# A change to a kernel

A Trainium2 kernel in raw Bass. Each change is traced through the code before it is run; then its result is given, and at the end why.

## The inputs

From the reference program:

~~~python
D_MODEL = 1024
BATCH = 1
SEQ = 256
DEPTH = 2
ATT_HEAD_DIM = D_MODEL // 16
FOX_HEADS = 4
MLSTM_HEADS = 4
MLSTM_HEAD_DIM = D_MODEL // 8
MOBA_HEADS = 4
FOX_W = FOX_HEADS * ATT_HEAD_DIM
MLSTM_W = MLSTM_HEADS * MLSTM_HEAD_DIM
MOBA_W = MOBA_HEADS * ATT_HEAD_DIM
MIX_W = FOX_W + MLSTM_W + MOBA_W
IN_SPLITS = [FOX_W, FOX_W, FOX_W, FOX_HEADS,
             MLSTM_W, MLSTM_W, MLSTM_W, MLSTM_HEADS, MLSTM_HEADS, MLSTM_W,
             MOBA_W, MOBA_W, MOBA_W]
IN_W = sum(IN_SPLITS)
ROPE_DIM = ATT_HEAD_DIM // 4
ROPE_THETA = 500000.0
Q_BLOCK = 128
MLSTM_CHUNK = 128
CONV_WIDTH = 4
MOBA_BLOCK = 256
MOBA_TOPK = 3
N_GROUPS = 4
EXPERTS_PER_GROUP = 8
N_EXPERTS = N_GROUPS * EXPERTS_PER_GROUP
EXPERT_TOPK = 2
D_EXPERT = 512
MOE_BLOCK = 128
ALPHA = (2 * DEPTH) ** 0.25
BETA = (8 * DEPTH) ** -0.25
EPS = 1e-5
kernel_name = 'hymba_fox_mlstm_moba_hmoe_deepnorm'
_drawn_inputs = setup_inputs
def setup_inputs(seed: int = 0) -> dict:
    key = jax.random.key(seed)
    ks = jax.random.split(key, 24)
    nrm = lambda k, shape, scale: jax.random.normal(k, shape, jnp.float32) * scale
    L, D = DEPTH, D_MODEL
    return {
        'x': nrm(ks[0], (BATCH, SEQ, D), 1.0),
        'positions': jnp.broadcast_to(jnp.arange(SEQ, dtype=jnp.int32)[None, :], (BATCH, SEQ)),
        'w_in': nrm(ks[1], (L, D, IN_W), D ** -0.5),
        'b_fox_f': 1.0 + nrm(ks[2], (L, FOX_HEADS), 0.1),
        'b_mlstm_i': nrm(ks[3], (L, MLSTM_HEADS), 0.1),
        'b_mlstm_f': 3.0 + nrm(ks[4], (L, MLSTM_HEADS), 0.5),
        'conv_w': nrm(ks[5], (L, CONV_WIDTH, 2 * MLSTM_W), CONV_WIDTH ** -0.5),
        'g_fox': 1.0 + nrm(ks[6], (L, FOX_W), 0.1),
        'g_mlstm': 1.0 + nrm(ks[7], (L, MLSTM_W), 0.1),
        'g_moba': 1.0 + nrm(ks[8], (L, MOBA_W), 0.1),
        'w_out': nrm(ks[9], (L, MIX_W, D), MIX_W ** -0.5 * BETA),
        'ln1_g': 1.0 + nrm(ks[10], (L, D), 0.1),
        'ln1_b': nrm(ks[11], (L, D), 0.02),
        'w_grp': nrm(ks[12], (L, D, N_GROUPS), D ** -0.5),
        'b_grp': nrm(ks[13], (L, N_GROUPS), 0.01),
        'w_exp_router': nrm(ks[14], (L, D, N_GROUPS, EXPERTS_PER_GROUP), D ** -0.5),
        'b_exp_router': nrm(ks[15], (L, N_GROUPS, EXPERTS_PER_GROUP), 0.01),
        'w_gate': nrm(ks[16], (L, N_EXPERTS, D, D_EXPERT), D ** -0.5),
        'w_up': nrm(ks[17], (L, N_EXPERTS, D, D_EXPERT), D ** -0.5),
        'w_down': nrm(ks[18], (L, N_EXPERTS, D_EXPERT, D), D_EXPERT ** -0.5 * BETA),
        'ln2_g': 1.0 + nrm(ks[19], (L, D), 0.1),
        'ln2_b': nrm(ks[20], (L, D), 0.02),
    }
def setup_inputs(seed=0):
    import zlib
    import numpy as np
    out = dict(_drawn_inputs(seed))
    spreads = {}
    factors = {'b_fox_f': 3.953, 'b_mlstm_i': 64.0, 'b_grp': 39.542, 'b_exp_router': 15.067}
    for name, (base, spread) in spreads.items():
        noise = np.random.default_rng([zlib.crc32(name.encode()), seed]).standard_normal(out[name].shape)
        drawn = base * np.exp(spread * noise) if base else spread * noise
        out[name] = jnp.asarray(drawn.astype(out[name].dtype))
    for name, factor in factors.items():
        out[name] = (out[name] * factor).astype(out[name].dtype)
    return out
~~~

## The kernel

This version passes the check below. Parts that the changes do not touch are left out, as marked.

~~~python
from contextlib import ExitStack
import math
import concourse.bass as bass
from concourse import mybir
ALU = mybir.AluOpType
ACT = mybir.ActivationFunctionType
F32 = mybir.dt.float32
BF16 = mybir.dt.bfloat16
I32 = mybir.dt.int32
AXX = mybir.AxisListType.X
P = 128
SEQ, D, DEPTH = 256, 1024, 2
TT = SEQ // P
KT = D // P
FH, FD = 4, 64
MH, MD = 4, 128
CONV = 4
ROPE_HALF = 8
NG, EG, NE, DE = 4, 8, 32, 512
# ... lines 20 to 25 stand in the diff
BIG = 1e30
# ... lines 27 to 33 stand in the diff
ACT_READ = [1, 2, 3, 4, 4, 4, 5, 6]
PAR_DMAS = 15
GCOL, LN1, LN2, PRM = 32, 40, 56, 72
class Steps:
    def __init__(self, eng, sem, base):
        self.eng, self.sem, self.base, self.n = eng, sem, base, 0
    def __call__(self, ins):
        self.n += 1
        ins.then_inc(self.sem, 1)
        self.eng.wait_ge(self.sem, self.base + self.n)
# ... lines 44 to 53 left out
def load_at(i):
    r, what = divmod(i, 3)
    return ((r + 1, "gate"), (r, "down"), (r + 1, "up"))[what]
# ... lines 57 to 66 left out
        for part in range(4):
# ... lines 68 to 81 left out
def build(nc, A, out):
    ctx = ExitStack()
    with ctx:
        def sb(name, shape, dt=F32):
# ... lines 86 to 104 stand in the diff
        rowsel = sb("rowsel", [3 * 8, 8], BF16)
        ident = sb("ident", [P, P])
# ... lines 107 to 119 stand in the diff
        ge = sb("ge", [P, 2, KT])
        pos_i = sb("pos_i", [P, TT], I32)
# ... lines 122 to 124 left out
        kk = sb("kk", [P, TT, ROPE_HALF])
        ang_s = sb("ang_s", [P, TT, ROPE_HALF])
# ... lines 127 to 144 stand in the diff
        em = sb("em", [P, 4, 2])
        mhalf = sb("mhalf", [P, TT])
        ms = sb("ms", [P, TT, HEADS])
        bns = sb("bns", [P, TT, 2, 6])
# ... lines 149 to 155 stand in the diff
        d4 = sb("d4", [P, TT, NG])
# ... lines 157 to 216 stand in the diff
        consts_ready = sem("consts_ready")
# ... lines 218 to 226 left out
        proj = sem("proj")
# ... lines 228 to 235 left out
        p_tr, pt_ready, pv_done, o_read = sem("p_tr"), sem("pt_ready"), sem("pv_done"), sem("o_read")
        y_gated, squared, y_ready = sem("y_gated"), sem("squared"), sem("y_ready")
# ... lines 238 to 242 left out
        masks_ready, counts, cnt_ready = sem("masks_ready"), sem("counts"), sem("cnt_ready")
# ... lines 244 to 249 stand in the diff
        low_used, last_half = sem("low_used"), sem("last_half")
        combined, silued, h_ready, h_tr, hT_ready = sem("combined"), sem("silued"), sem("h_ready"), sem("h_tr"), sem("hT_ready")
        wt_ready, y_dve, y_act = sem("wt_ready"), sem("y_dve"), sem("y_act")
        acc_done = sem("acc_done")
        out_sem = sem("out_sem")
        dve_held, act_held, pe_held, pool_held = sem("dve_held"), sem("act_held"), sem("pe_held"), sem("pool_held")
        block = ctx.enter_context(nc.Block())
        def bc(ap, shape):
            return ap.to_broadcast(shape)
        def slot(s, n=CH):
            return ring[:, s, 0:KT * n].rearrange("p (k n) -> p k n", k=KT)
        @block.sync
        def _(sp):
            with nc.allow_non_contiguous_dma(reason="256 positions"):
                sp.dma_start(pos_i[:, :], A["positions"][0].rearrange("(t p) -> p t", p=P)).then_inc(pos_in, 16)
            sp.dma_start(x[:, :, :], A["x"][0].rearrange("(t p) d -> p t d", p=P)).then_inc(x_in, 16)
            def load_chunk(l, c):
                s = slot(SLOT_OF[c])
                if c >= 8:
                    src = A["w_out"][l].rearrange("(k p) n -> p k n", k=KT)[:, :, (c - 8) * CH:(c - 7) * CH]
                    sp.dma_start(s[:, :, :], src).then_inc(chunk_in[c], 16)
                    return
                at = 0
                for a, b in COLS[c]:
                    src = A["w_in"][l].rearrange("(k p) n -> p k n", k=KT)[:, :, a:b]
                    sp.dma_start(s[:, :, at:at + b - a], src).then_inc(chunk_in[c], 16)
                    at += b - a
            def load_pair(l, u, part, e):
                w = {"gate": "w_gate", "up": "w_up", "down": "w_down"}[part]
                for q in range(2):
                    rows = slice(e[q], e[q] + 1) if isinstance(e[q], int) else bass.ds(e[q], 1)
                    src = A[w][l].rearrange("e (p k) n -> e p (k n)", p=P)[rows]
# ... lines 282 to 291 stand in the diff
            sp.wait_ge(par_issued, 1)
            done = 0
# ... lines 294 to 333 stand in the diff
                sp.wait_ge(x_done[tt], 1)
                sp.dma_start(out[0].rearrange("(t p) d -> t p d", p=P)[tt], x[:, tt, :]).then_inc(out_sem, 16)
            sp.wait_ge(out_sem, 16 * TT)
        @block.gpsimd
        def _(pool):
# ... lines 339 to 344 left out
            st(g.affine_select(out=ident[:, :], in_=ident[:, :], compare_op=ALU.not_equal, fill=1.0,
                               base=0, pattern=[[-1, P]], channel_multiplier=1))
            g.tensor_copy(identb[:, :], ident[:, :]).then_inc(ident_ready, 1)
# ... lines 348 to 369 stand in the diff
            g.affine_select(out=tri65[:, 0:NE], in_=tri65[:, 0:NE], compare_op=ALU.is_gt, fill=0.0,
                            base=0, pattern=[[1, NE]], channel_multiplier=-1)
            for i in range(2):
                st(g.affine_select(out=rowsel[:, :], in_=rowsel[:, :], compare_op=ALU.not_equal, fill=1.0,
                                   base=-8 * i, pattern=[[-1, 8]], channel_multiplier=1))
            g.affine_select(out=rowsel[:, :], in_=rowsel[:, :], compare_op=ALU.not_equal, fill=1.0,
# ... lines 376 to 382 stand in the diff
                st = Steps(pool, pool_step, l * POOL_LAYER_STEPS)
                pool.wait_ge(read_dve, 7 * l + DVE_READ[2])
                pool.wait_ge(read_act, 6 * l + ACT_READ[2])
                for tt in range(TT):
                    u = bqk[:, tt, :].rearrange("p (h d) -> p h d", d=FD)
# ... lines 388 to 397 left out
                def powers(n, of, to):
                    pool.wait_ge(var_ready, 6 * l + n + 1)
                    g.tensor_tensor(to, of, bc(mhalf[:, 0:1], of.shape) if len(of.shape) == 2 else
                                    bc(mhalf[:, :].unsqueeze(2), of.shape), ALU.pow).then_inc(rstd_ready, 1)
                def pick(r, dynamic, only=range(2)):
# ... lines 403 to 406 left out
                    last.then_inc(xg_ready, 1)
                def pick_rows():
                    pool.wait_ge(windows_ready, l + 1)
                    pool.wait_ge(tail_zero, l + 1)
                    pool.wait_ge(xs_dve, KT // 2 * (l + 1))
                    pool.wait_ge(xs_act, KT // 2 * (l + 1))
                    pool.sem_inc(pool_held, 1)
                    pick(0, None, (1,))
# ... lines 415 to 423 stand in the diff
                            pool.sem_inc(pool_held, 1)
                            pick(b, r + b)
                powers(0, ms[:, :, 0:2 * FH], ms[:, :, 0:2 * FH])
                powers(1, ms[:, :, 2 * FH:HEADS], ms[:, :, 2 * FH:HEADS])
                for q in range(2):
# ... lines 429 to 434 stand in the diff
                        pick_rows()
# ... lines 436 to 439 left out
        def _(act):
# ... lines 441 to 453 left out
            for l in range(DEPTH):
                st = Steps(act, act_step, l * ACT_LAYER_STEPS)
                evac_tr(l, 0)
                with nc.allow_non_contiguous_dma(reason="small parameters"):
                    act.dma_start(prm[0:GCOL, :], A["conv_w"][bass.ds(l, 1)].rearrange("a j (c p) -> (a j c) p", p=P)).then_inc(par_in, 16)
                    for i, n in enumerate(("b_fox_f", "b_mlstm_i", "b_mlstm_f")):
                        act.dma_start(bias12[:, 4 * i:4 * i + 4], A[n][bass.ds(l, 1)].to_broadcast([P, 4])).then_inc(par_in, 16)
                    for n, lo, hi in (("g_fox", GCOL, GCOL + 2), ("g_mlstm", GCOL + 2, GCOL + 6), ("g_moba", GCOL + 6, LN1),
                                      ("ln1_g", LN1, LN1 + 8), ("ln1_b", LN1 + 8, LN2), ("ln2_g", LN2, LN2 + 8), ("ln2_b", LN2 + 8, PRM)):
                        act.dma_start(prm[lo:hi, :], A[n][bass.ds(l, 1)].rearrange("a (k p) -> (a k) p", p=P)).then_inc(par_in, 16)
                    for i, n in enumerate(("ln1_g", "ln1_b")):
                        act.dma_start(ge[:, i, :], A[n][bass.ds(l, 1)].rearrange("a (p k) -> (a p) k", k=KT)).then_inc(par_in, 16)
                    act.dma_start(rb36[:, 0:NG], A["b_grp"][bass.ds(l, 1)].to_broadcast([P, NG])).then_inc(par_in, 16)
                    act.dma_start(rb36[:, NG:36], A["b_exp_router"][bass.ds(l, 1)].rearrange("a g e -> a (g e)").to_broadcast([P, NE])).then_inc(par_in, 16)
                act.sem_inc(par_issued, 1)
# ... lines 469 to 528 left out
                for what, n, part in mixer_order():
# ... lines 530 to 537 left out
                    elif what == "ropek":
                        act.wait_ge(rope_tr, 2 * l + 2)
                        a.activation(kb[:, :, :].rearrange("p c t -> p (c t)"), ps[7][:, :], ACT.Copy).then_inc(kb_ready, 1)
# ... lines 541 to 545 left out
                last.then_inc(squared, 1)
# ... lines 547 to 564 left out
                for k in range(1, KT, 2):
                    act.wait_ge(gathered, KT * l + k + 1)
                    a.activation(xs[:, k, 0:2 * SEQ], ps[4 + k % 4][:, :], ACT.Identity, bias=ge[:, 1, k:k + 1],
# ... lines 568 to 575 stand in the diff
                act.wait_ge(rows_ps, 2 * l + 2)
                a.activation(wrow.rearrange("p k t -> p (k t)"), ps[7][:, :], ACT.Copy).then_inc(rows_act, 1)
                with act.Fori(0, pairs - 1) as i:
                    n = act.snap(done + i)
                    act.wait_ge(gate_used, n + 2)
                    act.wait_ge(h_ready, n + 1)
                    a.activation(sil, ps[4][:, :], ACT.Silu).then_inc(silued, 1)
                    act.wait_ge(down_used, n + 1)
                    a.activation(ym[:, CH:2 * CH], ps[7][:, :], ACT.Copy).then_inc(y_act, 1)
                end = act.snap(done + pairs)
                act.wait_ge(down_used, end)
                a.activation(ym[:, CH:2 * CH], ps[7][:, :], ACT.Copy).then_inc(y_act, 1)
# ... lines 588 to 590 left out
        def _(dve):
            d = nc.vector
            st = Steps(dve, dve_setup, 0)
            for i in range(2):
                d.memset(cw[:, LN2 + KT * i:LN2 + KT * (i + 1)], 1.0 - i).then_inc(ln_unit, 1)
# ... lines 596 to 624 left out
            for l in range(DEPTH):
# ... lines 626 to 778 left out
                def mixed(tt, half):
                    if tt == 0:
                        dve.wait_ge(mix_half, 2 * l + half + 1)
                    else:
                        dve.wait_ge(proj, NCHUNK * l + 9 + half)
# ... lines 784 to 789 left out
                d.tensor_tensor(d4[:, :, :], lg[:, :, 0:NG], bc(gmx[:, :, :], [P, TT, NG]), ALU.subtract).then_inc(gdiff, 1)
# ... lines 791 to 808 left out
                d.tensor_tensor(mall[:, :, :], oh[:, 0], oh[:, 1], ALU.add).then_inc(masks_ready, 1)
# ... lines 810 to 812 left out
                d.tensor_copy(cnts[:, :], cnt).then_inc(cnt_ready, 1)
                st(d.tensor_scalar(novt[:, :], cnt, float(SLOTS), None, ALU.is_gt))
                st(d.scalar_tensor_tensor(novt[:, :], cnt, 2.0 * SLOTS, novt[:, :], ALU.is_gt, ALU.add))
                d.scalar_tensor_tensor(novt[:, :], cnt, 3.0 * SLOTS, novt[:, :], ALU.is_gt, ALU.add).then_inc(novt_ready, 1)
                dve.wait_ge(starts_ps, l + 1)
# ... lines 818 to 824 stand in the diff
                for k in range(2):
                    last = d.tensor_tensor(sel[:, k], oh[:, k], dall[:, :, :], ALU.mult)
                st(last)
# ... lines 828 to 833 stand in the diff
                for tt in range(TT):
                    last = d.scalar_tensor_tensor(hot[:, tt, :], iota_f[:, :], dsort[:, 1, tt, :], hot[:, tt, :],
                                                  ALU.is_equal, ALU.add)
                last.then_inc(hot_ready, 1)
                def rows_in(k):
                    dve.wait_ge(gathered, KT * l + k + 1)
# ... lines 840 to 846 left out
                st(d.tensor_reduce(first[:, :, :, :], sel[:, :, :, :], AXX, ALU.add))
                rows_in(0)
                st(d.tensor_tensor(dst[:, :, :, :], dsort[:, :, :, :], first[:, :, :, :], ALU.subtract))
                for k in range(2):
# ... lines 851 to 857 stand in the diff
                    last = d.tensor_tensor(sel[:, k], oh[:, k], bc(base_e[:, :].unsqueeze(1), [P, TT, NE]), ALU.mult)
                st(last)
                st(d.tensor_reduce(first[:, :, :, :], sel[:, :, :, :], AXX, ALU.add))
# ... lines 861 to 867 left out
                st(d.tensor_tensor(wgt[:, 1], wgt[:, 0], ex[:, :, :], ALU.mult))
# ... lines 869 to 894 stand in the diff
                d.tensor_copy(pcur[:, :], pcol[:, :])
                dve.wait_ge(rows_ps, 2 * l + 1)
                d.tensor_copy(drow.rearrange("p k t -> p (k t)"), ps[6][:, :]).then_inc(rows_dve, 1)
                dve.wait_ge(rows_dve, l + 1)
# ... lines 899 to 906 stand in the diff
                    dve.wait_ge(up_used, n + 1)
                    dve.wait_ge(silued, n + 1)
                    d.tensor_tensor(hid, sil, ps[5][:, :], ALU.mult).then_inc(h_ready, 1)
                    dve.wait_ge(h_tr, n + 1)
                    d.tensor_copy(hT.rearrange("p k s -> p (k s)"), ps[5][:, :]).then_inc(hT_ready, 1)
# ... lines 912 to 914 left out
                    d.tensor_tensor(wt, wt, w2, ALU.add).then_inc(wt_ready, 1)
                    sp_(d.tensor_scalar(pcur[:, :], pcur[:, :], float(2 * SLOTS), None, ALU.add))
                    dve.wait_ge(low_used, n + 1)
                    d.tensor_copy(ym[:, 0:CH], ps[6][:, :]).then_inc(y_dve, 1)
                    assert sp_.n == DVE_PAIR_STEPS, sp_.n
                layer_norm(1, lambda tt, half: dve.wait_ge(acc_done, 4 * l + 2 * half + tt + 1))
                assert st.n == DVE_LAYER_STEPS, st.n
            dve.wait_ge(ln_in, 32)
            for tt in range(TT):
                dve.wait_ge(normed, 4 * DEPTH + tt + 1)
# ... lines 925 to 928 left out
        def _(pe):
# ... lines 930 to 946 left out
            for l in range(DEPTH):
# ... lines 948 to 1095 left out
                for tt in range(TT):
                    for k in range(KT):
                        last = t.matmul(ps[5][:, tt * 64:tt * 64 + NG + NE], xT[:, k, tt * P:(tt + 1) * P], wr[:, k, :],
                                        start=(k == 0), stop=(k == KT - 1))
                last.then_inc(logits, 1)
                residual(0)
                keep_warm(4, WARM_CHOOSE)
# ... lines 1103 to 1110 stand in the diff
                pe.wait_ge(novt_ready, l + 1)
                t.matmul(ps[7][:, 0:2 * NE + 1], novt[:, :], tri65[:, :], start=True, stop=True).then_inc(over_ps, 1)
# ... lines 1113 to 1115 left out
                for k in range(KT):
                    if k >= 4:
                        pe.wait_ge((xs_dve, xs_act)[k % 2], KT // 2 * l + k // 2 - 1)
# ... lines 1119 to 1121 left out
                    last.then_inc(gathered, 1)
# ... lines 1123 to 1128 left out
                def combine_last(n):
                    pe.wait_ge(wt_ready, n + l + 1)
                    for half, made in ((0, y_dve), (1, y_act)):
                        pe.wait_ge(made, n + l + 1)
                        for tt in range(TT):
# ... lines 1134 to 1145 stand in the diff
                    for f in range(FT):
                        last = t.transpose(ps[5][:, f * P:(f + 1) * P], hid[:, f:DE:FT], ident[:, :])
                    last.then_inc(h_tr, 1)
                def add_rows(n):
                    pe.wait_ge(y_dve, n + l + 1)
                    pe.wait_ge(y_act, n + l + 1)
                    pe.wait_ge(wt_ready, n + l + 1)
                    combine()
                def down(n, i, final=False):
                    pe.wait_ge(hT_ready, n + 1)
                    for half in range(2):
                        if half == 1 and final:
# ... lines 1158 to 1169 stand in the diff
                    pe.wait_ge(xg_ready, n + 2)
                    pe.wait_ge(silued, n + 1)
                    spread(4, i, rows).then_inc(gate_used, 1)
                    turn(n)
# ... lines 1174 to 1189 stand in the diff
                    for k in range(2):
                        for tt in range(TT):
# ... lines 1192 to 1218 stand in the diff
def kernel(**inputs):
# ... lines 1220 to 1233 left out
~~~

## The check

Each version is built for the chip and then run in the instruction-level simulator with its race detector on. The run must end, and the outputs must be finite and agree with the reference within bounds. A version can fail by a data race, a semaphore race, a deadlock, NaN or inf, wrong values, a read of memory that it has not written, or a refusal by the build. The simulator fills memory that was never written with NaN and refuses most reads of bytes that still belong to an earlier tile. The race detector takes semaphore waits and drains, with what follows from them, as order. Queue order serves between TensorE's matmuls and transposes, except in the row-tile case below; on another engine it does not order a compute instruction's write after an earlier compute instruction's read, whatever the distance. It also counts as data races, when nothing orders them, two engines on one PSUM bank and 32-partition quadrant, reads included; two matmuls from different row tiles of one tiling mode into one bank and quadrant; and two Pool instructions in which different Q7 cores both read or both write the same 16 partitions, the cores being counted from each operand's start partition. A wait on an engine's compute instruction covers its earlier compute instructions. Most reads of SBUF or PSUM bytes last written under another tensor's name are refused, padding included.

## Change 1, to the kernel above

~~~diff
--- before.py
+++ after.py
@@ -20,6 +20,8 @@
 FT = DE // P
 SLOTS = 64
 EXTRA = 8
+FIRST, BODY, UNITS = 5, 10, 5
+ENTRIES = NE + 2 * BODY
 WIDE = 2 * SEQ + SLOTS
 ALPHA = (2 * DEPTH) ** 0.25
 EPS = 1e-5
@@ -27,7 +29,8 @@
 CH = 512
 NCHUNK = 10
 HEADS = 2 * FH + MH
-SLOT_OF = [0, 1, 2, 3, 4, 5, 6, 7, 6, 7]
+SLOT_OF = [6, 7, 0, 1, 2, 3, 4, 5, 6, 7]
+GROUPS, DONE, PAIRS, FINAL = ENTRIES, ENTRIES + 1, ENTRIES + 2, ENTRIES + 3
 COLS = [[(0, 512)], [(512, 772), (2308, 2316)], [(2828, 3340)], [(3340, 3596)], [(772, 1284)],
         [(1284, 1796)], [(1796, 2308)], [(2316, 2828)]]
 DVE_READ = [1, 2, 3, 4, 5, 6, 7, 7]
@@ -86,19 +89,24 @@
             return ctx.enter_context(nc.sbuf_tensor(name, shape, dt))
         def sem(name):
             return ctx.enter_context(nc.semaphore(name))
-        ring = sb("ring", [P, 8, KT * CH])
+        ring = sb("ring", [P, 2 * UNITS, KT * CH])
         x = sb("xres", [P, TT, D])
-        arena = sb("arena", [P, 5120])
-        bufa = arena[:, 0:2048]
-        bufe = arena[:, 2048:3072]
+        xf = x[:, :, :].rearrange("p t d -> p (t d)")
+        arena = sb("arena", [P, KT * WIDE])
         bufb = sb("bufb", [P, 2048])
-        bufc = sb("bufc", [P, 2048])
-        bufd = sb("bufd", [P, 1024])
-        qf, kf, qb, kb = (arena[:, 3072 + 512 * i:3584 + 512 * i].rearrange("p (c t) -> p c t", c=FH // 2)
+        bufh = sb("bufh", [P, 1024])
+        bufr = sb("bufr", [P, 1024])
+        lent = ring[:, 8:10, :].rearrange("p s n -> p (s n)")
+        bufc = lent[:, 0:2048]
+        qf, kf, qb, kb = (lent[:, 2048 + 512 * i:2560 + 512 * i].rearrange("p (c t) -> p c t", c=FH // 2)
                           for i in range(4))
-        Pm = sb("Pm", [P, 2, 3 * P])
-        Wm = sb("Wm", [P, 3 * P])
-        catT = sb("catT", [3 * 8, SEQ], BF16)
+        bufe = lent[:, 4096:5120]
+        Pm = lent[:, 5120:5888].rearrange("p (b n) -> p b n", b=2)
+        Wm = lent[:, 5888:6272]
+        bufd = lent[:, 6272:7296]
+        junk = lent[:, 7296:7808].rearrange("p (i t d) -> p i t d", i=4, t=TT)
+        prm = lent[0:PRM, 7808:7936]
+        catT = lent[0:3 * 8, 7952:8080].bitcast(BF16)
         gate8 = sb("gate8", [P, TT, 8])
         rest8 = sb("rest8", [P, TT, 8])
         gpad = sb("gpad", [P, TT, 3 * 8], BF16)
@@ -107,13 +115,11 @@
         identb = sb("identb", [P, P], BF16)
         maskb = sb("maskb", [P, P], BF16)
         tri_incl = sb("tri_incl", [P, P])
-        tri_strict = sb("tri_strict", [P, P])
         alpha_i = sb("alpha_i", [P, P])
-        iota_f = sb("iota_f", [P, 2 * SEQ])
+        iota_e = sb("iota_e", [P, NE])
         desc = sb("desc", [P, NE])
         base_e = sb("base_e", [P, NE])
         tri65 = sb("tri65", [NE, 2 * NE + 1])
-        iot8 = sb("iot8", [1, EXTRA * NE])
         pcol_i = sb("pcol_i", [P, 1], I32)
         pcol = sb("pcol", [P, 1])
         ones = sb("ones", [P, 1])
@@ -127,18 +133,16 @@
         ang_c = sb("ang_c", [P, TT, ROPE_HALF])
         cos = sb("cos", [P, TT, ROPE_HALF])
         sin = sb("sin", [P, TT, ROPE_HALF])
-        prm = sb("prm", [PRM, P])
         cw = sb("cw", [P, PRM])
-        bias12 = sb("bias12", [P, 12])
+        bias12 = lent[:, 7936:7948]
         rb36 = sb("rb36", [P, 36])
-        wr = sb("wr", [P, KT, NG + NE])
-        junk = sb("junk", [P, 4, TT, FD])
+        wr = bufh[:, 0:KT * (NG + NE)].rearrange("p (k e) -> p k e", k=KT)
         junk_m = bufc[:, 0:1024].rearrange("p (t n) -> p t n", t=TT)
-        z12 = sb("z12", [P, TT, 12])
-        az = sb("az", [P, TT, 8])
-        mn = sb("mn", [P, TT, 8])
-        ls = sb("ls", [P, TT, 8])
-        bcum = sb("bcum", [P, TT, 4])
+        z12 = bufr[:, 716:740].rearrange("p (t n) -> p t n", t=TT)
+        az = bufr[:, 740:756].rearrange("p (t n) -> p t n", t=TT)
+        mn = bufr[:, 756:772].rearrange("p (t n) -> p t n", t=TT)
+        ls = bufr[:, 772:788].rearrange("p (t n) -> p t n", t=TT)
+        bcum = bufr[:, 788:796].rearrange("p (t n) -> p t n", t=TT)
         nmx = sb("nmx", [P, 4, 2])
         stat = sb("stat", [P, 4, 2])
         rinv = sb("rinv", [P, 4, 2])
@@ -149,7 +153,7 @@
         mv = sb("mv", [P, TT, 2])
         rstd = sb("rstd", [P, TT])
         nmr = sb("nmr", [P, TT])
-        lg = sb("lg", [P, TT, 36])
+        lg = bufr[:, 0:72].rearrange("p (t n) -> p t n", t=TT)
         r1 = sb("r1", [P, TT, 1])
         g4 = sb("g4", [P, TT, NG])
         e4 = sb("e4", [P, TT, NG])
@@ -157,60 +161,61 @@
         s4 = sb("s4", [P, TT, 1])
         gmx = sb("gmx", [P, TT, 1])
         v12 = sb("v12", [P, 2, TT, 1])
-        emk = sb("emk", [P, TT, NE])
-        eq = sb("eq", [P, TT, NE])
-        oh = sb("oh", [P, 2, TT, NE])
-        mall = sb("mall", [P, TT, NE])
+        emk = bufr[:, 72:136].rearrange("p (t n) -> p t n", t=TT)
+        eq = bufr[:, 136:200].rearrange("p (t n) -> p t n", t=TT)
+        oh = bufr[:, 328:456].rearrange("p (i t n) -> p i t n", i=2, t=TT)
+        mall = bufr[:, 200:264].rearrange("p (t n) -> p t n", t=TT)
         dd = sb("dd", [P, TT, 1])
         ex = sb("ex", [P, TT, 1])
         wgt = sb("wgt", [P, 2, TT, 1])
         dst = sb("dst", [P, 2, TT, 1])
-        novt = Wm[0:NE, 2 * P:3 * P]
-        cnts = Wm[0:NE, P:2 * P]
-        starts = sb("starts", [P, 3 * NE + 1])
-        delta = sb("delta", [P, NE])
-        dall = sb("dall", [P, TT, NE])
-        sel = sb("sel", [P, 2, TT, NE])
+        novt = bufb[0:NE, P:2 * P]
+        cnts = bufb[0:NE, 0:P]
+        starts = bufr[:, 584:681]
+        delta = bufr[:, 684:716]
+        dall = bufr[:, 264:328].rearrange("p (t n) -> p t n", t=TT)
+        sel = bufr[:, 456:584].rearrange("p (i t n) -> p i t n", i=2, t=TT)
         dsort = sb("dsort", [P, 2, TT, 1])
         first = sb("first", [P, 2, TT, 1])
         beyond = sb("beyond", [P, 2, TT, 1])
         wst = sb("wst", [1, NE])
         tabx = sb("tabx", [1, EXTRA])
-        tabw = sb("tabw", [1, NE + EXTRA + 1], I32)
+        tabw = sb("tabw", [1, ENTRIES + 1], I32)
         pcur = sb("pcur", [P, 1])
-        tabf = sb("tabf", [1, 48])
-        tabi = sb("tabi", [1, 48], I32)
+        tabf = sb("tabf", [1, ENTRIES + 4])
+        tabi = sb("tabi", [1, ENTRIES + 4], I32)
         total = sb("total", [1, 1])
-        xT = bufa[:, :].rearrange("p (k t) -> p k t", k=KT)
+        xT = arena[:, 0:2048].rearrange("p (k t) -> p k t", k=KT)
         y = x[:, :, :]
         lnp = ring[:, 0, 0:2 * D].rearrange("p (i n) -> p i n", i=2)
         v = bufb[:, :].rearrange("p (t n) -> p t n", t=TT)
         yT = bufb[:, :].rearrange("p (k t) -> p k t", k=KT)
         drow = bufb[:, 0:512].rearrange("p (k t) -> p k t", k=2)
         wrow = bufb[:, 512:1024].rearrange("p (k t) -> p k t", k=2)
-        sil = bufb[:, 1024:1536]
-        hid = bufb[:, 1536:2048]
+        sil = xf[:, 0:512]
+        hid = xf[:, 512:1024]
+        ym = xf[:, 1024:2048]
+        iota_f = bufb[:, 1024:1536]
+        iota_fi = bufb[:, 1536:2048].bitcast(I32)
         qkm = bufc[:, :].rearrange("p (c t) -> p c t", c=8)
-        hot = bufc[:, 0:1024].rearrange("p (t s) -> p t s", t=TT)
+        hot = bufh[:, 0:1024].rearrange("p (t s) -> p t s", t=TT)
         xs = arena[:, 0:KT * WIDE].rearrange("p (k s) -> p k s", k=KT)
         xg = [[piece.rearrange("p (k s) -> p k s", k=KT) for piece in two] for two in
-              ((bufc[:, 0:512], bufc[:, 512:1024]), (arena[:, 4608:5120], Pm.rearrange("p b n -> p (b n)")[:, 256:768]))]
-        ym = bufc[:, 1024:2048]
+              ((bufb[:, 1024:1536], bufb[:, 1536:2048]), (bufh[:, 0:512], bufh[:, 512:1024]))]
         sg = bufd[:, :].rearrange("p (t n) -> p t n", t=TT)
-        hT = bufd[:, 0:512].rearrange("p (k s) -> p k s", k=FT)
-        wt = bufd[:, 768:1024]
+        hT = bufr[:, 0:512].rearrange("p (k s) -> p k s", k=FT)
+        wt = bufr[:, 512:768]
+        w2 = bufr[:, 768:1024]
         bqk = bufd[:, :].rearrange("p (t n) -> p t n", t=TT)
         PT = bufe[:, 0:768].rearrange("p (b n) -> p b n", b=2)
         rt = bufe[:, 768:1024].rearrange("p (i h d) -> p i h d", i=4, h=8)
-        cmp8 = Wm[0:1, 0:EXTRA * NE].rearrange("p (b e) -> p b e", b=EXTRA)
-        iota_i = bufc[:, 0:2 * SEQ].bitcast(I32)
+        cmp8 = bufb[0:1, 2 * P:2 * P + EXTRA * NE].rearrange("p (b e) -> p b e", b=EXTRA)
+        iota_i = bufc[:, 0:NE].bitcast(I32)
         desc_i = bufc[:, 512:512 + NE].bitcast(I32)
-        iot8_i = bufc[0:1, 1024:1024 + EXTRA * NE].bitcast(I32)
-        w2 = Pm[:, 0, 0:SEQ]
         ps = [ctx.enter_context(nc.psum_tensor(f"ps{i}", [P, 512], F32)) for i in range(8)]
         x_in, pos_in = sem("x_in"), sem("pos_in")
         chunk_in = [sem(f"chunk_in{c}") for c in range(NCHUNK)]
-        expert_in = [sem(f"expert_in{u}") for u in range(4)]
+        expert_in = [sem(f"expert_in{u}") for u in range(UNITS)]
         par_issued = sem("par_issued")
         par_in, wr_in, ln_in, ln_unit = sem("par_in"), sem("wr_in"), sem("ln_in"), sem("ln_unit")
         inv_ready, ident_ready = sem("inv_ready"), sem("ident_ready")
@@ -244,6 +249,7 @@
         novt_ready, starts_ps, over_ps = sem("novt_ready"), sem("starts_ps"), sem("over_ps")
         dst_ready, rows_ps, rows_dve, rows_act = sem("dst_ready"), sem("rows_ps"), sem("rows_dve"), sem("rows_act")
         table_ready = sem("table_ready")
+        iota_int, iota_ready = sem("iota_int"), sem("iota_ready")
         windows_ready, hot_ready, tail_zero = sem("windows_ready"), sem("hot_ready"), sem("tail_zero")
         gathered, xs_dve, xs_act, xg_ready = sem("gathered"), sem("xs_dve"), sem("xs_act"), sem("xg_ready")
         gate_used, up_used, down_used = sem("gate_used"), sem("up_used"), sem("down_used")
@@ -282,10 +288,10 @@
                     sp.dma_start(ring[:, 2 * u + q, :],
                                  src.rearrange("a p n -> (a p) n")).then_inc(expert_in[u], 16)
             def load_last(l, e):
-                for half, landed in ((0, expert_in[3]), (1, last_half)):
+                for half, landed in ((0, expert_in[2]), (1, last_half)):
                     for q in range(2):
                         src = A["w_down"][l].rearrange("e (p f) n -> e p f n", p=P)[bass.ds(e[q], 1)]
-                        sp.dma_start(ring[:, 6 + q, :].rearrange("p (f n) -> p f n", f=FT)[:, :, half * CH:(half + 1) * CH],
+                        sp.dma_start(ring[:, 4 + q, :].rearrange("p (f n) -> p f n", f=FT)[:, :, half * CH:(half + 1) * CH],
                                      src.rearrange("a p f n -> (a p) f n")[:, :, half * CH:(half + 1) * CH]).then_inc(landed, 16)
             load_chunk(0, 0)
             load_chunk(0, 1)
@@ -294,40 +300,45 @@
             for l in range(DEPTH):
                 for c in range(0 if l else 2, 8):
                     if l > 0:
-                        used, n = ((gate_used, done), (down_used, done_but_1), (up_used, done), (down_used, done))[c // 2]
+                        used, n = ((up_used, done_but_1), (down_used, done_but_1), (up_used, done), (down_used, done))[c // 2]
                         sp.wait_ge(used, n)
                     load_chunk(l, c)
+                for c in (8, 9):
+                    sp.wait_ge(proj, NCHUNK * l + c - 7)
+                    load_chunk(l, c)
                 for u, (part, e) in enumerate((("gate", (0, 1)), ("up", (0, 1)), ("gate", (2, 3)))):
-                    sp.wait_ge(proj, NCHUNK * l + 2 * u + 2)
+                    sp.wait_ge(proj, NCHUNK * l + 2 * u + 4)
                     load_pair(l, u, part, e)
-                for c in (8, 9):
-                    sp.wait_ge(proj, NCHUNK * l + c - 1)
-                    load_chunk(l, c)
+                sp.wait_ge(squared, 9 * (l + 1))
+                sp.wait_ge(pv_done, HEADS * (l + 1))
+                load_pair(l, 4, "up", (2, 3))
                 sp.wait_ge(proj, NCHUNK * l + 10)
                 load_pair(l, 3, "down", (0, 1))
-                sp.wait_ge(table_ready, l + 1)
-                groups = sp.value_load(tabi[0:1, 40:41], min_val=NE // 8, max_val=(NE + EXTRA) // 8)
-                def load_group(r0, count):
-                    for i in range(3, 3 + count):
-                        r, part = load_at(i)
-                        if (i, count) == (9, 7):
-                            r, part = 3, "down"
+                def load_next(i, r0=None):
+                    r, part = load_at(i)
+                    e = (2 * r, 2 * r + 1)
+                    old, freed = load_at(i - UNITS) if i > 3 else (0, "gate")
+                    n = done + old + 1
+                    if r0 is not None:
                         e = [sp.value_load(tabi[0:1, bass.ds(2 * r0 + 2 * r + q, 1)], min_val=0, max_val=NE - 1)
                              for q in range(2)]
-                        before, freed = load_at(i - 4) if i > 3 else (0, "up")
-                        sp.wait_ge({"gate": gate_used, "up": up_used, "down": down_used}[freed], done + r0 + before + 1)
-                        if (i, count) == (9, 7):
-                            load_last(l, e)
-                        else:
-                            load_pair(l, (i + 2) % 4, part, e)
-                sp.wait_ge(gate_used, done + 1)
-                load_pair(l, 0, "up", (2, 3))
-                with sp.Fori(0, groups - 1) as i:
-                    load_group(4 * i, 12)
-                last = sp.value_load(tabi[0:1, 43:44], min_val=NE // 2 - 4, max_val=(NE + EXTRA) // 2 - 4)
-                load_group(last, 7)
-                done_but_1, done = sp.snap(done + last + 3), sp.snap(done + last + 4)
-            sp.wait_ge(gate_used, done)
+                        n = n + r0
+                    sp.wait_ge({"gate": gate_used, "up": up_used, "down": down_used}[freed], n)
+                    load_pair(l, (i + 2) % UNITS, part, e)
+                for i in range(3, 3 * FIRST):
+                    load_next(i)
+                sp.wait_ge(table_ready, l + 1)
+                groups = sp.value_load(tabi[0:1, GROUPS:GROUPS + 1], min_val=1, max_val=2)
+                with sp.Fori(0, groups) as i:
+                    r0 = sp.snap(BODY * i)
+                    for i in range(3 * FIRST, 3 * (FIRST + BODY)):
+                        load_next(i, r0)
+                final = sp.value_load(tabi[0:1, FINAL:FINAL + 1], min_val=FIRST + BODY - 1, max_val=FIRST + 2 * BODY - 1)
+                e = [sp.value_load(tabi[0:1, bass.ds(2 * final + (2 + q), 1)], min_val=0, max_val=NE - 1) for q in range(2)]
+                sp.wait_ge(down_used, done + final)
+                load_last(l, e)
+                done_but_1, done = sp.snap(done + final + 1), sp.snap(done + final + 2)
+            sp.wait_ge(down_used, done_but_1)
             for i, name in enumerate(("ln2_g", "ln2_b")):
                 sp.dma_start(lnp[:, i, :], A[name][DEPTH - 1:DEPTH].to_broadcast([P, D])).then_inc(ln_in, 16)
             for tt in range(TT):
@@ -348,22 +359,19 @@
             g.memset(mhalf[:, :], -0.5).then_inc(normed, 1)
             g.memset(ones[:, :], 1.0).then_inc(normed, 1)
             g.memset(tri_incl[:, :], 1.0)
-            g.memset(tri_strict[:, :], 1.0)
+            g.memset(tabw[:, :], 0.0)
+            g.memset(tabf[:, :], float(NE - 1))
             g.memset(maskb[:, :], 0.0)
             g.memset(tri65[:, :], 1.0)
             g.memset(rowsel[:, :], 0.0)
             g.memset(total[:, :], 0.0)
-            g.iota(iota_i[:, :], pattern=[[1, 2 * SEQ]], base=0, channel_multiplier=0)
+            g.iota(iota_i[:, :], pattern=[[1, NE]], base=0, channel_multiplier=0)
             g.iota(desc_i[:, :], pattern=[[-1, NE]], base=NE, channel_multiplier=0)
-            g.iota(iot8_i[:, :], pattern=[[1, EXTRA], [0, NE]], base=0, channel_multiplier=0)
-            st(g.iota(pcol_i[:, :], pattern=[[0, 1]], base=0, channel_multiplier=1))
-            g.tensor_copy(iota_f[:, :], iota_i[:, :])
+            st(g.iota(pcol_i[:, :], pattern=[[0, 1]], base=1, channel_multiplier=1))
+            g.tensor_copy(iota_e[:, :], iota_i[:, :])
             g.tensor_copy(desc[:, :], desc_i[:, :])
-            g.tensor_copy(iot8[:, :], iot8_i[:, :])
             g.tensor_copy(pcol[:, :], pcol_i[:, :])
             g.affine_select(out=tri_incl[:, :], in_=tri_incl[:, :], compare_op=ALU.is_ge, fill=0.0,
-                            base=0, pattern=[[1, P]], channel_multiplier=-1)
-            g.affine_select(out=tri_strict[:, :], in_=tri_strict[:, :], compare_op=ALU.is_gt, fill=0.0,
                             base=0, pattern=[[1, P]], channel_multiplier=-1)
             g.affine_select(out=maskb[:, :], in_=maskb[:, :], compare_op=ALU.is_ge, fill=-BIG,
                             base=0, pattern=[[-1, P]], channel_multiplier=1)
@@ -376,7 +384,7 @@
                             base=-16, pattern=[[-1, 8]], channel_multiplier=1)
             st(g.affine_select(out=tri65[:, NE:2 * NE], in_=tri65[:, NE:2 * NE], compare_op=ALU.is_ge, fill=0.0,
                                base=0, pattern=[[1, NE]], channel_multiplier=-1))
-            g.tensor_scalar(base_e[:, :], iota_f[:, 0:NE], float(SLOTS), None, ALU.mult)
+            g.tensor_scalar(base_e[:, :], iota_e[:, :], float(SLOTS), None, ALU.mult)
             g.tensor_scalar(alpha_i[:, :], ident[:, :], ALPHA, None, ALU.mult).then_inc(consts_ready, 1)
             pool.wait_ge(trig, 2)
             for l in range(DEPTH):
@@ -415,9 +423,9 @@
                     pick(1, None)
                     pool.wait_ge(table_ready, l + 1)
                     pool.sem_inc(pool_held, 1)
-                    groups = pool.value_load(tabi[0:1, 40:41], min_val=NE // 8, max_val=(NE + EXTRA) // 8)
-                    done = pool.value_load(tabi[0:1, 41:42], min_val=0, max_val=DEPTH * (NE + EXTRA) // 2)
-                    with pool.Fori(0, 2 * groups - 1) as i:
+                    groups = pool.value_load(tabi[0:1, GROUPS:GROUPS + 1], min_val=1, max_val=2)
+                    done = pool.value_load(tabi[0:1, DONE:DONE + 1], min_val=0, max_val=DEPTH * ENTRIES // 2)
+                    with pool.Fori(0, FIRST * groups + 2) as i:
                         r = pool.snap(2 * i + 2)
                         for b in range(2):
                             pool.wait_ge(up_used, done + 2 * i + (b + 1))
@@ -429,6 +437,10 @@
                     for tt in range(TT):
                         powers(2 + 2 * q + tt, mv[:, tt, 1:2], rstd[:, tt:tt + 1])
                     if q == 0:
+                        pool.wait_ge(proj, NCHUNK * (l + 1))
+                        g.iota(iota_fi, pattern=[[1, 2 * SEQ]], base=1, channel_multiplier=0).then_inc(iota_int, 1)
+                        pool.wait_ge(iota_int, l + 1)
+                        g.tensor_copy(iota_f, iota_fi).then_inc(iota_ready, 1)
                         pool.wait_ge(gathered, KT * l + 1)
                         pool.sem_inc(pool_held, 1)
                         g.memset(xs[:, :, 2 * SEQ:WIDE], 0.0).then_inc(tail_zero, 1)
@@ -568,8 +580,8 @@
                                  scale=ge[:, 0, k:k + 1]).then_inc(xs_act, 1)
                 act.wait_ge(table_ready, l + 1)
                 act.sem_inc(act_held, 1)
-                pairs = act.value_load(tabi[0:1, 42:43], min_val=NE // 2, max_val=(NE + EXTRA) // 2)
-                done = act.value_load(tabi[0:1, 41:42], min_val=0, max_val=DEPTH * (NE + EXTRA) // 2)
+                pairs = act.value_load(tabi[0:1, PAIRS:PAIRS + 1], min_val=NE // 2, max_val=ENTRIES // 2)
+                done = act.value_load(tabi[0:1, DONE:DONE + 1], min_val=0, max_val=DEPTH * ENTRIES // 2)
                 first_pair = act.snap(done + 1)
                 act.wait_ge(gate_used, first_pair)
                 a.activation(sil, ps[4][:, :], ACT.Silu).then_inc(silued, 1)
@@ -818,7 +830,7 @@
                 rank = ps[5][:, 0:TT * NE].rearrange("p (t e) -> p t e", t=TT)
                 def by_choice(of):
                     return of.unsqueeze(1).unsqueeze(1).to_broadcast([P, 2, TT, NE])
-                d.tensor_copy(tabw[:, NE + EXTRA:NE + EXTRA + 1], total[:, :])
+                d.tensor_copy(tabw[:, ENTRIES:ENTRIES + 1], total[:, :])
                 d.tensor_copy(tabw[:, 0:NE], ps[6][0:1, 0:NE]).then_inc(windows_ready, 1)
                 st(d.tensor_copy(starts[:, 0:NE], ps[6][:, 0:NE]))
                 st(d.tensor_tensor(dall[:, :, :], rank, bc(starts[:, 0:NE].unsqueeze(1), [P, TT, NE]), ALU.add))
@@ -828,6 +840,7 @@
                 st(d.tensor_reduce(dsort[:, :, :, :], sel[:, :, :, :], AXX, ALU.add))
                 dve.wait_ge(over_ps, l + 1)
                 d.tensor_copy(starts[:, NE:3 * NE + 1], ps[7][:, 0:2 * NE + 1])
+                dve.wait_ge(iota_ready, l + 1)
                 for tt in range(TT):
                     last = d.tensor_scalar(hot[:, tt, :], iota_f[:, :], dsort[:, 0, tt, :], None, ALU.is_equal)
                 st(last)
@@ -851,7 +864,7 @@
                     last = d.tensor_tensor(sel[:, k], oh[:, k], bc(delta[:, :].unsqueeze(1), [P, TT, NE]), ALU.mult)
                 st(last)
                 st(d.tensor_reduce(beyond[:, :, :, :], sel[:, :, :, :], AXX, ALU.add))
-                st(d.scalar_tensor_tensor(beyond[:, :, :, :], dst[:, :, :, :], float(SLOTS), beyond[:, :, :, :], ALU.is_ge, ALU.mult))
+                st(d.scalar_tensor_tensor(beyond[:, :, :, :], dst[:, :, :, :], float(SLOTS + 1), beyond[:, :, :, :], ALU.is_ge, ALU.mult))
                 rows_in(2)
                 st(d.tensor_tensor(dst[:, :, :, :], dst[:, :, :, :], beyond[:, :, :, :], ALU.add))
                 for k in range(2):
@@ -869,26 +882,25 @@
                 d.tensor_tensor(dst[:, :, :, :], dst[:, :, :, :], first[:, :, :, :], ALU.add).then_inc(dst_ready, 1)
                 rows_in(6)
                 st(d.tensor_tensor(cmp8[:, :, :], bc(starts[0:1, 2 * NE:3 * NE].unsqueeze(1), [1, EXTRA, NE]),
-                                   iot8[:, :].rearrange("p (b e) -> p b e", b=EXTRA), ALU.is_le))
+                                   bc(iota_e[0:1, 0:EXTRA].unsqueeze(2), [1, EXTRA, NE]), ALU.is_le))
                 st(d.tensor_reduce(tabf[:, NE:NE + EXTRA], cmp8[:, :, :], AXX, ALU.add))
                 st(d.tensor_scalar(tabf[:, NE:NE + EXTRA], tabf[:, NE:NE + EXTRA], float(NE - 1), None, ALU.min))
                 st(d.scalar_tensor_tensor(wst[:, :], starts[0:1, NE:2 * NE], -float(SLOTS), starts[0:1, 0:NE], ALU.mult, ALU.add))
                 for b in range(EXTRA):
-                    last = d.tensor_scalar(cmp8[:, b, :], iota_f[0:1, 0:NE], tabf[:, NE + b:NE + b + 1], None, ALU.is_equal)
+                    last = d.tensor_scalar(cmp8[:, b, :], iota_e[0:1, :], tabf[:, NE + b:NE + b + 1], None, ALU.is_equal)
                 st(last)
                 st(d.tensor_tensor(cmp8[:, :, :], cmp8[:, :, :], bc(wst[:, :].unsqueeze(1), [1, EXTRA, NE]), ALU.mult))
                 st(d.tensor_reduce(tabx[:, :], cmp8[:, :, :], AXX, ALU.add))
                 st(d.tensor_tensor(tabx[:, :], tabx[:, :], base_e[0:1, 1:1 + EXTRA], ALU.add))
                 d.tensor_scalar(tabw[:, NE:NE + EXTRA], tabx[:, :], 0.0, float(2 * SEQ), ALU.max, ALU.min)
-                d.tensor_copy(tabf[:, 0:NE], iota_f[0:1, 0:NE])
-                d.tensor_copy(tabf[:, 44:45], total[:, :])
-                d.tensor_scalar(tabf[:, 41:42], total[:, :], 4.0, None, ALU.mult)
-                st(d.tensor_scalar(tabf[:, 40:41], starts[0:1, 3 * NE:3 * NE + 1], 0.0, float(NE // 8), ALU.is_gt, ALU.add))
-                d.tensor_scalar(tabf[:, 43:44], tabf[:, 40:41], 4.0, -4.0, ALU.mult, ALU.add)
-                d.tensor_scalar(tabf[:, 45:46], tabf[:, 40:41], -1.0, None, ALU.add)
-                st(d.tensor_scalar(tabf[:, 42:43], tabf[:, 40:41], 4.0, None, ALU.mult))
-                d.tensor_tensor(total[:, :], total[:, :], tabf[:, 40:41], ALU.add)
-                d.tensor_copy(tabi[:, 0:46], tabf[:, 0:46]).then_inc(table_ready, 1)
+                d.tensor_copy(tabf[:, 0:NE], iota_e[0:1, :])
+                d.tensor_scalar(tabf[:, DONE:DONE + 1], total[:, :], float(BODY), float(NE // 2 * l), ALU.mult, ALU.add)
+                st(d.tensor_scalar(tabf[:, GROUPS:GROUPS + 1], starts[0:1, 3 * NE:3 * NE + 1], 0.0, 1.0, ALU.is_gt, ALU.add))
+                d.tensor_scalar(tabf[:, PAIRS:PAIRS + 1], tabf[:, GROUPS:GROUPS + 1], float(BODY), float(FIRST + 1), ALU.mult, ALU.add)
+                st(d.tensor_scalar(tabf[:, FINAL:FINAL + 1], tabf[:, GROUPS:GROUPS + 1], float(BODY), float(FIRST - 1), ALU.mult, ALU.add))
+                d.scalar_tensor_tensor(total[:, :], tabf[:, GROUPS:GROUPS + 1], -1.0, total[:, :], ALU.add, ALU.add)
+                d.tensor_copy(tabi[:, 0:FINAL + 1], tabf[:, 0:FINAL + 1]).then_inc(table_ready, 1)
+                dve.wait_ge(gathered, KT * (l + 1))
                 d.memset(wt, 0.0).then_inc(wt_ready, 1)
                 d.memset(ym[:, 0:CH], 0.0).then_inc(y_dve, 1)
                 d.memset(ym[:, CH:2 * CH], 0.0).then_inc(y_act, 1)
@@ -899,8 +911,8 @@
                 dve.wait_ge(rows_act, l + 1)
                 dve.wait_ge(table_ready, l + 1)
                 dve.sem_inc(dve_held, 1)
-                pairs = dve.value_load(tabi[0:1, 42:43], min_val=NE // 2, max_val=(NE + EXTRA) // 2)
-                done = dve.value_load(tabi[0:1, 41:42], min_val=0, max_val=DEPTH * (NE + EXTRA) // 2)
+                pairs = dve.value_load(tabi[0:1, PAIRS:PAIRS + 1], min_val=NE // 2, max_val=ENTRIES // 2)
+                done = dve.value_load(tabi[0:1, DONE:DONE + 1], min_val=0, max_val=DEPTH * ENTRIES // 2)
                 with dve.Fori(0, pairs) as i:
                     n = dve.snap(done + i)
                     sp_ = Steps(dve, dve_pair, n * DVE_PAIR_STEPS)
@@ -1103,8 +1115,8 @@
                 pe.wait_ge(masks_ready, l + 1)
                 t.matmul(ps[4][0:NE, 0:P], mall[:, 0, :], bc(ones[:, :], [P, P]), start=True, stop=False)
                 t.matmul(ps[4][0:NE, 0:P], mall[:, 1, :], bc(ones[:, :], [P, P]), start=False, stop=True).then_inc(counts, 1)
-                t.matmul(ps[5][:, 0:NE], tri_strict[:, :], mall[:, 0, :], start=True, stop=True)
-                t.matmul(ps[5][:, NE:2 * NE], tri_strict[:, :], mall[:, 1, :], start=True, stop=False)
+                t.matmul(ps[5][:, 0:NE], tri_incl[:, :], mall[:, 0, :], start=True, stop=True)
+                t.matmul(ps[5][:, NE:2 * NE], tri_incl[:, :], mall[:, 1, :], start=True, stop=False)
                 t.matmul(ps[5][:, NE:2 * NE], bc(ones[:, :], [P, P]), mall[:, 0, :], start=False, stop=True).then_inc(counts, 1)
                 pe.wait_ge(cnt_ready, l + 1)
                 t.matmul(ps[6][:, 0:NE], cnts[:, :], tri65[:, 0:NE], start=True, stop=True).then_inc(starts_ps, 1)
@@ -1134,12 +1146,12 @@
                             t.matmul(ps[2 * half + tt][:, :], wt[:, tt * P:(tt + 1) * P], ym[:, half * CH:(half + 1) * CH],
                                      start=False, stop=True).then_inc(acc_done, 1)
                 def arrived(gg, i):
-                    pe.wait_ge(expert_in[i % 4], gg * 96 + 32 * (i // 4 + 1))
+                    pe.wait_ge(expert_in[i % UNITS], gg * 192 + 32 * (i // UNITS + 1 + l * (9 + (i % UNITS < 3))))
                 def spread(bank, i, rows):
                     for k in range(KT):
                         for q in range(2):
                             last = t.matmul(ps[bank][64 * q:64 * q + 64, :], rows[q][:, k, 0:SLOTS],
-                                            slot(2 * (i % 4) + q)[:, k, :], start=(k == 0), stop=(k == KT - 1))
+                                            slot(2 * (i % UNITS) + q)[:, k, :], start=(k == 0), stop=(k == KT - 1))
                     return last
                 def turn(n):
                     pe.wait_ge(h_ready, n + 1)
@@ -1158,12 +1170,12 @@
                             pe.wait_ge(last_half, 32 * (l + 1))
                         for f in range(FT):
                             for q in range(2):
-                                w = ring[:, 2 * (i % 4) + q, :].rearrange("p (f n) -> p f n", f=FT)
+                                w = ring[:, 2 * (i % UNITS) + q, :].rearrange("p (f n) -> p f n", f=FT)
                                 last = t.matmul(ps[6 + half][64 * q:64 * q + 64, :], hT[:, f, 64 * q:64 * q + 64],
                                                 w[:, f, half * CH:(half + 1) * CH], start=(f == 0), stop=(f == FT - 1))
                         last.then_inc((low_used, down_used)[half], 1)
-                def pair(gg, rr, before_last=False):
-                    n = pe.snap(4 * gg + rr)
+                def pair(gg, rr):
+                    n = pe.snap(BODY * gg + (NE // 2 * l + rr))
                     i = 2 + 3 * rr
                     rows = xg[(rr + 1) % 2]
                     arrived(gg, i)
@@ -1174,16 +1186,14 @@
                     add_rows(n)
                     arrived(gg, i + 1)
                     down(n, i + 1)
-                    if before_last:
-                        add_rows(n + 1)
                     arrived(gg, i + 2)
                     spread(5, i + 2, rows).then_inc(up_used, 1)
                 pe.wait_ge(windows_ready, l + 1)
                 pe.sem_inc(pe_held, 1)
                 first_rows = [xs, xg[0][1]]
-                groups_before = pe.value_load(tabw[0:1, NE + EXTRA:NE + EXTRA + 1], min_val=0, max_val=DEPTH * (NE + EXTRA) // 8)
-                arrived(groups_before, 0)
-                pe.wait_ge(xg_ready, 4 * groups_before + 1)
+                over = pe.value_load(tabw[0:1, ENTRIES:ENTRIES + 1], min_val=0, max_val=DEPTH)
+                arrived(over, 0)
+                pe.wait_ge(xg_ready, pe.snap(BODY * over + (NE // 2 * l + 1)))
                 spread(4, 0, first_rows).then_inc(gate_used, 1)
                 pe.wait_ge(dst_ready, l + 1)
                 for bank, col in ((6, dst), (7, wgt)):
@@ -1192,27 +1202,26 @@
                             last = t.matmul(ps[bank][:, k * SEQ + tt * P:k * SEQ + (tt + 1) * P], bc(col[:, k, tt, :], [P, P]),
                                             ident[:, :], start=True, stop=True)
                     last.then_inc(rows_ps, 1)
-                arrived(groups_before, 1)
+                arrived(over, 1)
                 spread(5, 1, first_rows).then_inc(up_used, 1)
-                pe.wait_ge(table_ready, l + 1)
-                pe.sem_inc(pe_held, 1)
-                groups = pe.value_load(tabi[0:1, 40:41], min_val=NE // 8, max_val=(NE + EXTRA) // 8)
                 pe.wait_ge(rows_dve, l + 1)
                 pe.wait_ge(rows_act, l + 1)
                 pe.sem_inc(pe_held, 1)
-                with pe.Fori(0, groups - 1) as g:
-                    gg = pe.snap(groups_before + g)
-                    for rr in range(4):
+                for rr in range(FIRST):
+                    pair(over, rr)
+                pe.wait_ge(table_ready, l + 1)
+                pe.sem_inc(pe_held, 1)
+                groups = pe.value_load(tabi[0:1, GROUPS:GROUPS + 1], min_val=1, max_val=2)
+                with pe.Fori(0, groups) as g:
+                    gg = pe.snap(over + g)
+                    for rr in range(FIRST, FIRST + BODY):
                         pair(gg, rr)
-                rest = pe.value_load(tabi[0:1, 45:46], min_val=NE // 8 - 1, max_val=(NE + EXTRA) // 8 - 1)
-                gg = pe.snap(groups_before + rest)
-                for rr in range(3):
-                    pair(gg, rr, rr == 2)
-                n = pe.snap(4 * gg + 3)
+                gg = pe.snap(over + groups)
+                n = pe.snap(BODY * gg + (NE // 2 * l + FIRST))
                 turn(n)
-                arrived(gg, 11)
-                down(n, 11, True)
-                combine_last(pe.snap(4 * gg + 4))
+                arrived(gg, 3 * FIRST + 2)
+                down(n, 3 * FIRST + 2, True)
+                combine_last(pe.snap(BODY * gg + (NE // 2 * l + FIRST + 1)))
 _INS = ['x', 'positions', 'w_in', 'b_fox_f', 'b_mlstm_i', 'b_mlstm_f', 'conv_w', 'g_fox', 'g_mlstm', 'g_moba',
         'w_out', 'ln1_g', 'ln1_b', 'w_grp', 'b_grp', 'w_exp_router', 'b_exp_router', 'w_gate', 'w_up', 'w_down',
         'ln2_g', 'ln2_b']
~~~

### Trace

1. The hunks in order.
 - Constants: FIRST 5, BODY 10, UNITS 5, ENTRIES 52; SLOT_OF and table columns 52 to 55.
 - SBUF: `ring` grows to 10 slots. `lent` (slots 8, 9) takes the mixer buffers, `prm`, `bias12`, `catT`. `bufr`, `bufh` and `bufb` take router and expert buffers. `sil`, `hid`, `ym` move into x.
 - Semaphores: five `expert_in`, plus `iota_int`, `iota_ready`.
 - SP: chunk, pair and last loads reordered for five units.
 - Pool: setup constants, 1-based iota and pcol, pick loop count.
 - ACT and DVE: table columns, limits, one wait before the memsets.
 - PE: `arrived`, `spread`, `down`, `pair` and the tail; `before_last` is removed.

2. Space. ring 163840, arena 4608*4 = 18432, x 8192, bufb 8192, bufh 4096, bufr 4096: 206848 bytes. The usable space is about 208 KiB, leaving about 6,000. Printed small tensors: five matrices or masks 2048; iota_e, desc, base_e 384; tri65 260; cw 288; rb36 144; tables 212+224+224; gates and rope about 600; the rest about 800. That is near 5.2 KB. Some declarations are left out, so the total cannot be closed; nothing printed exceeds the limit.

3. `lent` layout: bufc to 2048, qf..kb to 4096, bufe to 5120, Pm to 5888, Wm to 6272, bufd to 7296, junk to 7808, prm to 7936, bias12 to 7948, catT 7952 to 8080, of 8192. No overlap. All are views of `ring`, so the name rule holds.

4. Unit arithmetic. PE index i uses unit i % 5; SP's `load_next(i)` fills (i+2) % 5. SP i=3: gate of pair 2 into unit 0, waiting gate_used >= done+1, correct. SP i=4: load_at(-1) is (0,"up"), unit 1, correct. Middle, i=15: load_at(10) is (4,"up"). Last in the loop, i=44: (15,"up"). `load_last` is index 47, unit 2, after load_at(40) = (13,"down"), needing down_used >= done+14; FINAL is 14 for one group. Correct.

5. Arrivals. One group makes 48 loads: units 0 to 2 get 10, units 3 and 4 get 9; ten further pairs add 6 per unit, 192 in semaphore value. PE's final index 17 with gg=1 waits 192+32*4 = 320, ten loads. Layer 1 adds l*(10 or 9). These agree.

6. Does layer 1 overwrite live weights? Unit 3 last holds index 43, up of pair 14: `up_used, done_but_1` = 15. Unit 0: index 45, down 14. Unit 1: up 15. Unit 2: down 15. All four waits match. Unit 4's last is gate 15, index 44; ACT's `prm` DMA follows `evac_tr(l, 0)`, whose wait line is not printed. Slot 0's `lnp` waits `down_used, done_but_1`, correct.

7. Unit 4's first load waits `squared` 9*(l+1) and `pv_done` 12*(l+1). The number of squared increments is in left-out lines; the printed part does not contradict it.

8. 1-based positions. rank with tri_incl, iota from 1, `SLOTS + 1`, and pcol from 1 all shift together; windows in tabw remain 0-based column starts. Sorted position s+1 matches hot column s. Consistent.

9. Is iota_f written safely over yT? Pool waits proj 10*(l+1), after the output matmuls; DVE waits `iota_ready`. xg[0] later covers iota_f, behind xs_dve/xs_act, hence behind gathered and hot. Closed.

10. ym in x: DVE waits `gathered, KT*(l+1)` before the memsets, so PE's gather reads are over. ACT's first sil waits gate_used, later on PE. wt overlaps starts and sel; `st(... FINAL ...)` waits past their last DVE reads. Closed.

11. Table. groups=1: PAIRS = 16, DONE = 10*total + 16*l, FINAL = 14; groups=2: 26 and 24. Entries 40 to 51 hold expert 31 from the memset, with windows 0 and no matching dst, so weight zero. Two st calls replace two, so the step count holds. Pool picks 2 + 2*(5g+2) = 10g+6, equal to PAIRS.

12. Does the removed `before_last` carry work? `add_rows(n)` waits y_dve >= n+l+1. The memset gives 1, so pair 0 adds the zero rows and pair n adds the rows of pair n-1. With l=0 and groups=1, PE runs rr 0..4, then 5..14:
 - rr=0: zeros; down of pair 0.
 - rr=7: rows of pair 6; down of pair 7.
 - rr=14: rows of pair 13; down of pair 14, then up 15.
 - Tail: n=15, `turn(15)`, `down(15, 17, True)`, `combine_last(16)`, waiting 17, that is pair 15's rows.
 
 In the old tail `if before_last: add_rows(n + 1)` added pair 14's rows before the final turn. No new line does so.

13. Could turn or the final down combine them? `turn` waits h_ready and transposes hid. `down` with final only waits last_half. Neither calls `combine`. The printed calls that add rows are `add_rows(n)` in `pair` and `combine_last`.

14. Does it stop instead? ACT overwrites its half of ym after down_used for pair 15, which arrives; whether the printed `pe` waits of 17 are reached rests partly on left-out DVE lines. So pair 14's rows in that half are simply replaced. Its last weight product never enters ps[0..3].

15. Is that pair ever harmless? With groups=2 the dropped pair is 24, zero-weight padding. That needs an expert with more than 64 of the 512 assignments; the mean is 16, and the group bias is about 0.4 and the expert bias about 0.15 against unit-scale logits, so it is unlikely. With groups=1 experts 28 and 29 are not combined for any token that chose them.

16. Weighing: loading, arrival counts, 1-based ranks and the overlays close as far as printed. Space and unseen squared counts remain small risks. The missing `add_rows` for the next-to-last pair is met on every schedule without overflow and leaves that pair's rows out of the sums. The forecast is wrong values.

Verdict before the run: it gives wrong values (chance of passing: 5 in 100).

### Result

The version failed with a data race.

~~~text
PsumBankConflict: PSUM bank conflict (core 0): PE WRITE(ps7) and the earlier Activation READ(ps7) both use PSUM bank 7, partitions 0-31, and nothing orders them: the earlier instruction is Activation instruction #150 and engine PE is only synchronized with Activation instructions through #149.
Prior Instruction I-3305 : ACT Activation wait:S[down_used]>=R[Activation_tmp_3300] out=[dt.float32@xres_set+1536:[[2048, 128], [1, 512]]] in=[dt.float32@ps7_set:[[512, 128], [1, 512]], 0, 1, 0] func=ActivationFunctionType.Copy  update:S[y_act]++1
Current Instruction I-6493 :  PE Matmult wait:S[last_half]>=32 out=[dt.float32@ps7_set:[[512, 64], [1, 512]]] in=[dt.float32@ring_set+16896:[[40960, 128], [1, 512]], dt.float32@bufr_set:[[1024, 128], [1, 64]]] start_tensor_calc=True stop_tensor_calc=False tile_size=(128, 64) tile_position=(0, 0) 
~~~

## Trying a fix

Step 12 found the missing `add_rows` for pair 14. Its `y_act` wait is also lost: PE's final `down(n, 3 * FIRST + 2, True)` waits for `last_half>=32`, then writes `ps7` while Activation #150 may still copy it into `ym`. The repair restores the combine and its waits.

~~~diff
--- before.py
+++ after.py
@@ -1220,4 +1220,5 @@
                 n = pe.snap(BODY * gg + (NE // 2 * l + FIRST))
                 turn(n)
+                add_rows(n)
                 arrived(gg, 3 * FIRST + 2)
                 down(n, 3 * FIRST + 2, True)
~~~

With n = 15, `add_rows(n)` waits for the `y_act` count raised by pair 14's copy, then combines its rows before `down` can replace `ps[7]` or `ym`. The order `turn`, `add_rows`, `down` is that of `pair`, so each pair again has one combine and no cycle is added. Space and step counts stay. Layer 1's reuse of `lent`, `bufh` and `bufr` rests partly on left-out waits and is the chief remaining risk. Chance of passing: 76 in 100.

The patched version passed the check.

The run confirms that the one added line closes the conflict and that the outputs then agree with the reference; the patched version was not run on a chip. It cures the fault: the call restores both the order and pair 14's sum. It puts back the one call that the change had dropped from the tail and leaves the rest of the change as it is. Layer 1's reuse of `lent`, `bufh` and `bufr`, which the forecast rested partly on left-out waits, raised no fault.

## Why change 1 failed

A wait covers another engine's access only up to the signal it counts. In each trip ACT issues the `sil` activation before the `ps[7]` copy, so h_ready, which follows silued, does not cover that copy. Before the change `add_rows(n + 1)` in the tail did, by `pe.wait_ge(y_act, n + l + 1)`.

On a chip pair 14's rows would not be combined in any case, by the code. The Trainium skill's PSUM page says an overlapping ACT read and PE write of one bank and quadrant raises PSUM_COLLISION. Not run.

The trace in hindsight. Steps 12 and 13 found the removed `add_rows(n + 1)` and saw that no new line replaces it, but treated the call as arithmetic only. Step 13 reads `down` as one that "only waits last_half", though it also waits hT_ready, and turns to `combine`; the bank that `down` writes was never matched with its reader. Step 14 asks only whether a wait stalls. Step 4 also has a slip without bearing on the result: `load_at(10)` is (3,"down"), not (4,"up").

Listing the waits that go with the removed call, and then the ACT loop's order of `silued` and the `ps[7]` copy, would have shown the race.

Step 16 therefore ranked wrong values first, although a missing order is found during the run, before outputs are compared. The missing `add_rows` that step 12 found is real too, by the code.

To carry over. When a call that also waits is dropped, list its waits and, for each PSUM bank or buffer that the code after it touches, find which remaining wait covers the last conflicting access by another engine, in that engine's program order.
